# Two-layer transformer trunk with mixed attention and product-key expert lookup

A Trainium2 kernel in raw Bass, and a series of changes to it. Each change is traced through the code, then its result is given.

A Python-built list `STEPS` fixes one order of work for two layers, one prompt block and two sample blocks, and each engine program but SP's walks that list with the same running counts `mm`, `t` and `slot`. TensorE projects into two alternating PSUM banks `mmb` and transposes into `trb`; ScalarE copies them out, raising `mm_free` and `t_free`; VectorE does norms, top-k search and expert arithmetic. Weight tiles stream into a ring `wt` of `WRING` = 3 slots that `load_plan` schedules and `weights()` consumes, guarded by `w_in_slot`. Expert rows are gathered into a ring of `RING` = 15, and `weave` spreads those gathers among the next block's steps. Modulation rows are summed by "madd" steps and broadcast by "row" steps and turned into columns by "cols" steps.

## The inputs

The reference program's inputs, by name, type and shape:

~~~text
x_prompt: float32 [1, 128, 1024]
x_sample: float32 [1, 256, 1024]
c: float32 [1, 1024]
cache_diff_k: float32 [1, 2, 128, 4, 2, 32]
cache_diff_v: float32 [1, 2, 128, 4, 64]
cache_mla_ckv: float32 [1, 2, 128, 128]
cache_mla_krope: float32 [1, 2, 128, 32]
cache_gqa_k: float32 [1, 2, 128, 2, 64]
cache_gqa_v: float32 [1, 2, 128, 2, 64]
c_ctx: float32 [1024]
w_mod: float32 [2, 1024, 6144]
b_mod: float32 [2, 6144]
w_in: float32 [2, 1024, 1952]
diff_lambda: float32 [2, 4, 32]
diff_subln_g: float32 [2, 64]
mla_q_norm_g: float32 [2, 256]
mla_kv_norm_g: float32 [2, 128]
mla_w_uq: float32 [2, 256, 384]
mla_w_ukv: float32 [2, 128, 512]
gqa_q_norm_g: float32 [2, 64]
gqa_k_norm_g: float32 [2, 64]
w_out: float32 [2, 1024, 1024]
ln1_g: float32 [2, 1024]
ln1_b: float32 [2, 1024]
ln2_g: float32 [2, 1024]
ln2_b: float32 [2, 1024]
peer_wq: float32 [2, 1024, 2048]
peer_keys: float32 [2, 8, 2, 128, 128]
peer_u: float32 [2, 16384, 1024]
peer_v: float32 [2, 16384, 1024]
~~~

## The kernel

This version passes the check below. Parts that the changes do not touch are left out, as marked.

~~~python
import itertools
import math
from contextlib import ExitStack
import concourse.bass as bass
from concourse import mybir
F32 = mybir.dt.float32
I32 = mybir.dt.int32
U32 = mybir.dt.uint32
ALU = mybir.AluOpType
ACT = mybir.ActivationFunctionType
X = mybir.AxisListType.X
P = 128
D = 1024
KT = D // P
L = 2
PAST = 128
GRID_W = 64
EPS = 1e-6
ALPHA = (2 * L) ** 0.25
N_EXP = 128 * 128
TOPK = 16
R_HEADS = 8
SLOTS = R_HEADS * TOPK
AQ, AK, AV, CQ, CKV, KR, GQ, GK, GV, WIN = 0, 256, 512, 768, 1024, 1152, 1184, 1696, 1824, 1952
CA_K, CA_V, CA_CKV, CA_KR, CA_GK, CA_GV, CA_N = 0, 256, 512, 640, 672, 800, 928
G_Q, G_K, G_SUB, G_KV, G_CQ, G_N = 0, 64, 128, 192, 320, 576
WT = 2048 + 256
IN_T = 8
IN_C = WIN // IN_T
OUT_T = 4
WQ_T = 8
MOD_T = 4
UQ_N = 384
UKV_N = 512
MATS = 20
SCALE = [32 ** -0.5] * 8 + [96 ** -0.5] * 4 + [64 ** -0.5] * 8
RING = 15
WRING = 3
HALF = SLOTS // 2
PART = SLOTS // 4
TOKS = P // PART
STRIP = PART * PART // TOKS
GELU_C = (2 / math.pi) ** 0.5
RROWS = 2
BLOCKS = {"P": (0,), "S": (1, 2)}
KEYS = {"P": 1, "S": 3}
KV = 3840
AREA = KV + 4224
def lambda_init(l):
    return 0.8 - 0.6 * math.exp(-0.3 * l)
COST = {"mod": 2.8, "madd": 1.3, "cols": 1.5, "ln1": 5.5, "h_t": 2.5, "win": 6.8, "prep": (1.2, 7, 2.6, 3), "k_t": 2, "q_t": 4, "q_rope": 1.5,
        "qm_t": 1, "cache_t": 2, "kv_mla": 5, "heads": 2, "mix": 1, "wout": 3.6, "ln_x": (2.5, 5.2, 2.5),
        "ln_h": 5.2, "route": 1.5, "topk": 4.7, "pick": (4.4, 6.5, 4.4, 6.5), "fin": (1.3, 6.5, 2.5), "idx_t": 1}
def cost_of(x):
    c = COST[x[0]]
    c = c[x[4]] if type(c) is tuple else c
    return c / len(win_pieces(x[1], x[2])) if x[0] == "win" else c
PREP_PIECES = {"P": 2, "S": 4}
HEAD_TURNS = 3
WIN_ORDER = (3, 4, 5, 6, 7, 0, 1, 2)
def ln1_steps(l, s, b):
    return [("ln1", l, s, b, 0), ("h_t", l, s, b, 0)]
def win_pieces(l, s):
    return range(2) if (l, s) == (1, "S") else (len(BLOCKS[s]),)
def win_steps(l, s):
    out = []
    for n in WIN_ORDER:
        out += [("win", l, s, n, j) for j in win_pieces(l, s)]
        if n == 4:
            out += [("prep", l, s, b, 0) for b in BLOCKS[s]]
        if n == 7:
            out += [("prep", l, s, b, i) for b in BLOCKS[s] for i in range(1, max(PREP_PIECES[s] - 1, 2))]
    if s == "S":
        out += [("prep", l, s, b, 3) for b in BLOCKS[s]]
    return out
def key_steps(l, s):
    out = [("k_t", l, s, b, 0) for b in BLOCKS[s]]
    if s == "S":
        out += [("cache_t", l, s, 0, 0)]
    return out + [("kv_mla", l, s, 0, 0)]
def block_steps(l, s, b):
    out = [("q_t", l, s, b, 0), ("q_rope", l, s, b, 0), ("qm_t", l, s, b, 0)]
    out += [("heads", l, s, b, i) for i in range(MATS + HEAD_TURNS)]
    out += [("mix", l, s, b, 0), ("h_t", l, s, b, 1)]
    out += [("wout", l, s, b, n) for n in range(OUT_T)]
    out += [("ln_x", l, s, b, i) for i in range(3)] + [("ln_h", l, s, b, 0), ("h_t", l, s, b, 2)]
    for n in range(WQ_T + 1):
        out += [("route", l, s, b, n)]
        if n >= 2:
            out += [("topk", l, s, b, n - 2)]
        if n - 2 == R_HEADS // 2 - 1:
            out += [("pick", l, s, b, i) for i in (0, 1)]
        if n == WQ_T - 1:
            out += [("idx_t", l, s, b, 0)]
    return out + [("topk", l, s, b, R_HEADS - 1)] + [("pick", l, s, b, i) for i in (2, 3)] + [("idx_t", l, s, b, 1)]
def mod_steps(l, rows_=range(6)):
    return [("mod", l, "", row, c) for row in rows_ for c in range(MOD_T)]
def fill(steps, fillers, after):
    out, todo, due = [], list(fillers), 0
    for x in steps:
        out.append(x)
        due += after.get(x[0], 0)
        out += todo[:int(due)]
        todo, due = todo[int(due):], due % 1
    return out + todo
BEHIND = 4
LEAD = PART + 2 * BEHIND
BLEND = "u" * LEAD + ("vvvv" + "uuuu") * ((SLOTS - LEAD) // 4) + "v" * (SLOTS - (SLOTS - LEAD))
H_BACK = 96
PACE = {"u": 0.5, "v": 1.0}
def weave(l, b, side, beside=()):
    out = []
    cost, done = sum(cost_of(x) for x in side if x not in beside), 0
    count = {"u": 0, "v": 0}
    acts_due = []
    ahead = [0.0] + list(itertools.accumulate(PACE[kind] for kind in BLEND[4:]))
    def gathers_to(n):
        while sum(count.values()) < n:
            at = sum(count.values())
            kind = BLEND[at]
            k = count[kind]
            run = len(BLEND[at:n]) - len(BLEND[at:n].lstrip(kind))
            if kind == "v":
                run = -(-run // 4) * 4
            run = min(run, k // PART * PART + PART - k)
            if kind == "u" and acts_due:
                run = min(run, acts_due[0] - k)
            out.append((kind, l, "", b, (k, run)))
            count[kind] += run
            if acts_due and (count["u"] == acts_due[0] or kind == "v" and count["u"] == SLOTS):
                out.append(("act", l, "", b, acts_due.pop() // PART - 1))
            if kind == "u" and count[kind] % PART == 0:
                out.append(("gelu", l, "", b, count[kind] // PART - 1))
                acts_due.append(count[kind] + BEHIND)
    gathers_to(4)
    for x in side:
        out.append(x)
        done += 0 if x in beside else cost_of(x)
        gathers_to(4 + sum(w <= ahead[-1] * done / cost + 1e-6 for w in ahead[1:]))
    gathers_to(2 * SLOTS)
    return out
def fins(l, b):
    return [("fin", l, "", b, i) for i in range(3)]
def early_mod(x):
    return x[0] == "mod" and (x[1] == 0 or x[3] < 4)
def plan():
# ... lines 147 to 156 left out
    steps += fill(prompt[:mix], mod_steps(0, (2,)) + [("madd", 0, "", 0, 1)] + mod_steps(0, (3, 4)) + rest[:2],
                  {"k_t": 1, "kv_mla": 1, "q_t": 1, "qm_t": 2, "heads": 0.45})
    steps += prompt[mix:project] + [("madd", 0, "", 0, 2), ("cols", 0, "", 0, 1)] + fill(prompt[project:norm], rest[2:7], {"ln_x": 2})
    steps += fill(prompt[norm:cut], rest[7:] + [("madd", 0, "", 0, 3), ("cols", 1, "", 0, 0)], {"route": 1, "pick": 4})
    sample = win_steps(0, "S")
    project = [x for x in sample if x[0] == "win"]
    search = fill(prompt[cut:], project, {"topk": 1, "pick": 2})
    steps += weave(0, 0, search + [x for x in sample if x[0] != "win"] + key_steps(0, "S") + block_steps(0, "S", 1), project)
    steps += weave(0, 1, fins(0, 0) + block_steps(0, "S", 2) + mod_steps(1, (4, 5)) + [("cols", 1, "", 0, 1)])
    steps += weave(0, 2, fins(0, 1) + ln1_steps(1, "P", 0) + win_steps(1, "P") + key_steps(1, "P") + block_steps(1, "P", 0))
    steps += weave(1, 0, fins(0, 2) + ln1_steps(1, "S", 1) + ln1_steps(1, "S", 2) + win_steps(1, "S") + key_steps(1, "S")
                   + block_steps(1, "S", 1))
    steps += weave(1, 1, fins(1, 0) + block_steps(1, "S", 2))
    steps += weave(1, 2, fins(1, 1)) + fins(1, 2)
    return with_h(steps)
def with_h(steps):
    for i in range(3 * L):
        l, b = divmod(i, 3)
        at = next(j for j, x in enumerate(steps) if x[0] == "h_t" and x[1] == l and x[3:] == (b, 2))
        if i > 0:
            was = divmod(i - 1, 3)
            at = max(at, next(j for j, x in enumerate(steps) if x[0] == "v" and (x[1], x[3]) == was and x[4][0] >= H_BACK))
        assert at < steps.index(("u", l, "", b, (0, 4)))
        steps = steps[:at + 1] + [("h_b", l, "", b, 0)] + steps[at + 1:]
    return steps
def rows_wanted(x):
    kind, l, s, b, e = x
    st = {"P": 0, "S": 1}.get(s, int(b > 0))
    return tuple(16 * l + (2 * r + st if r < 6 else 6 + r) for r in
                 {("ln_x", 0): (2,), ("ln_x", 2): (6, 7), ("fin", 0): (5,), ("fin", 2): (8, 9)}.get((kind, e), ()))
def with_rows(steps):
    def after(i, x):
        kind, l, s, b, e = x
        if kind == "fin":
            return i - 2 if e == 0 else steps.index((kind, l, s, b, 0))
        return steps.index({0: ("wout", l, s, b, OUT_T - 2), 2: ("ln_x", l, s, b, 0)}[e])
    put, released = {}, []
    for i, x in enumerate(steps):
        for j in rows_wanted(x):
            mods = [m for m, y in enumerate(steps) if y[0] == "mod" and y[1] == j // 16 and y[3] == j % 16 // 2]
            if mods and early_mod(steps[mods[-1]]):
                mods = [next(m for m, y in enumerate(steps) if y[0] == "madd" and m > mods[-1])]
            at = max([after(i, x)] + mods[-1:]) + 1
            while any(y[0] == "win" and y[4] == 1 and y[2] == "S" for y in steps[at:at + 1]):
                at += 1
            assert at <= i and (len(released) < RROWS or released[-RROWS] < at), (x, j)
            released.append(i)
            put.setdefault(at, []).append(("row", x[1], "", 0, j))
    return [y for i, x in enumerate(steps) for y in put.get(i, []) + [x]]
STEPS = with_rows(plan())
MODS = [x for x in STEPS if x[0] == "mod"]
EARLY = sum(early_mod(x) for x in MODS)
SUMS = sum(x[0] == "madd" for x in STEPS)
MOD_RING = RING // 2
assert all(early_mod(x) for x in MODS[:EARLY])
def route_banks(e, mm):
    return (mm + 1, mm) if e == 1 else (mm, mm + (e < WQ_T))
def banks_used(x):
    kind, l, s, i, e = x
    if early_mod(x):
        return 0, 0
    if kind == "heads":
        return int(e < MATS), int(2 <= e < MATS + 2)
    if kind == "route":
        return (e < WQ_T) + (e > 0), 0
    if kind == "win":
        return int(e == win_pieces(l, s)[-1]), 0
    return {"idx_t": (0, 1), "act": (0, 1), "cond": (0, 1), "mod": (1, 0), "cols": (1, 0), "row": (2, 0), "h_t": (0, 2), "k_t": (0, 2), "q_t": (1, 2), "qm_t": (0, 1),
            "cache_t": (0, 2), "kv_mla": (4 + KEYS.get(s, 0), 0), "wout": (1, 0)}.get(kind, (0, 0))
def walk():
    mm = t = slot = 0
    for x in STEPS:
        yield x, mm, t, slot
        a, b = banks_used(x)
        mm, t = mm + a, t + b
        if x[0] in "uv":
            slot += x[4][1]
GATHERS = [(x[0], (3 * x[1] + x[3]) * SLOTS + x[4][0] + i) for x in STEPS if x[0] in "uv" for i in range(x[4][1])]
def column(i):
    return i // PART * PART + i % 4 * (PART // 4) + i % PART // 4
def load_plan():
    at = list(enumerate(STEPS))
    tiles = []
    for i, (kind, l, s, b, e) in at:
        if kind == "mod" and not early_mod((kind, l, s, b, e)):
            tiles.append([("mod", l, MOD_T * b + e), i, i])
        if kind == "win" and e == win_pieces(l, s)[0]:
            tiles.append([("win", l, b), i, i])
        if kind == "win":
            tiles[-1][2] = i
        if kind == "kv_mla":
            tiles.append([("ukv", l, 0), i, i])
        if kind == "q_t":
            tiles.append([("uq", l, 0), i, i])
        if kind == "wout":
            tiles.append([("wout", l, e), i, i])
        if kind == "route" and e < WQ_T:
            tiles.append([("wq", l, e), i, i + 1])
        if kind == "route" and e > 0:
            tiles[-1 - (e < WQ_T)][2] = i
    out = []
    for n, (what, first, last) in enumerate(tiles):
        issue = tiles[n - WRING][2] + 1 if n >= WRING else 0
        assert issue <= first, (what, issue, first)
        out.append((issue, first, "tile", n, what))
    for l in range(L):
# ... lines 263 to 265 left out
def trunk_program(nc, t_in, t_out):
    with ExitStack() as ctx:
        def sb(name, shape, dt=F32):
            return ctx.enter_context(nc.sbuf_tensor(name, shape, dt))
        def ps(name, shape):
            return ctx.enter_context(nc.psum_tensor(name, shape, F32))
        def sem(name):
            return ctx.enter_context(nc.semaphore(name))
# ... lines 274 to 311 left out
        ob = ps("ob", [P, 512])
        def cut(t, at, shape):
            n = int(math.prod(shape))
            v = t[:, at:at + n]
            if len(shape) == 2:
                v = v.rearrange("p (a b) -> p a b", b=shape[1])
            if len(shape) == 3:
                v = v.rearrange("p (a b c) -> p a b c", b=shape[1], c=shape[2])
            return v
        def proj(b):
            j = max(b - 1, 0)
            return wide[:, j * WIN:(j + 1) * WIN]
        def part(l, b):
            return (3 * l + b) % 2
        def views(first, last, *shapes):
            out, at = [], first
            for shape in shapes:
                out.append(cut(area, at, shape))
                at += int(math.prod(shape))
            assert at <= last, (at, last)
            return out
# ... lines 333 to 344 left out
        def mod_slot(k):
            i = k % MOD_RING
            return expert[:, 2 * i:2 * i + 2, :].rearrange("p a d -> p (a d)")
# ... lines 348 to 395 left out
        def counter():
            seen = {}
            def count(name, n=1):
                seen[name] = seen.get(name, 0) + n
                return seen[name]
            return count
# ... lines 402 to 478 left out
        def _(pe):
# ... lines 480 to 482 left out
            def mm_bank(u):
                if u >= 2:
                    pe.wait_ge(mm_free, u - 1)
                return mmb[u % 2]
            def t_bank(u):
                if u >= 1:
                    pe.wait_ge(t_free, u)
                return trb
            def weights():
                nonlocal tile
                pe.wait_ge(w_in_slot[tile % WRING], 16 * (tile // WRING + 1))
                tile += 1
                return wt[:, (tile - 1) % WRING, :]
            for (kind, l, s, b, e), mm, t, slot in walk():
                B = BLOCKS.get(s, ())
                NB, KB = len(B), KEYS.get(s, 0)
                K = KB * P
# ... lines 500 to 505 left out
                if kind == "mod":
                    k = n("mods") - 1
                    early = early_mod((kind, l, s, b, e))
                    if k == 0:
                        pe.wait_ge(t_free, 1)
                    if early:
                        if sums > 0:
                            pe.wait_ge(mods_summed, sums)
                        pe.wait_ge(mod_landed[k % MOD_RING], 16 * (k // MOD_RING + 1))
                        w, at_c, fresh = mod_slot(k), e * 256, e // 2 not in begun
# ... lines 516 to 520 left out
                    for kt in range(KT):
                        q = 32 * (kt % 4)
                        m = pe.matmul((acc if early else bank)[q:q + 32, at_c:at_c + 256], csp[:, kt, at:at + 32],
                                      w[:, kt * 256:(kt + 1) * 256],
                                      start=fresh and kt < 4, stop=kt >= 4, skip_group_check=True)
                    m.then_inc(mod_full if early else mm_full, 1)
                if kind == "madd":
                    sums += 1
                    begun = set()
                if kind == "cols":
                    pe.wait_ge(mods_summed, sums)
                    if n("mods", 0) > EARLY:
                        pe.wait_ge(mod_added, n("mods", 0) - EARLY)
                    bank = mm_bank(mm)
                    at = 16 * l + 6 * e
                    for kt in range(KT):
                        m = pe.matmul(bank[:, 4 * kt:4 * kt + 4], mods[:, kt * P:(kt + 1) * P], sel[:, at:at + 4],
                                      start=True, stop=True)
                    m.then_inc(mm_full, 1)
                if kind == "row":
                    pe.wait_ge(mods_summed, sums)
                    if n("mods", 0) > EARLY:
                        pe.wait_ge(mod_added, n("mods", 0) - EARLY)
                    for half in range(2):
                        pe.matmul(mm_bank(mm + half)[:], sel[:, e:e + 1].to_broadcast([P, P]),
                                  mods[:, half * 512:half * 512 + 512], start=True, stop=True).then_inc(mm_full, 1)
                if kind == "h_t":
                    pe.wait_ge(tok_ready, n("tok"))
                    src = tok[:]
                    for half in range(2):
                        bank = t_bank(t + half)
                        for q in range(4):
                            c = 4 * half + q
                            m = pe.transpose(bank[:, q * P:(q + 1) * P], src[:, c * P:(c + 1) * P], ident[:])
                        m.then_inc(t_full, 1)
                if kind == "win":
                    pieces = win_pieces(l, s)
                    if e == pieces[0]:
                        if b == WIN_ORDER[0]:
                            pe.wait_ge(t_free, t)
                        win_bank, w_win = mm_bank(mm), weights()
                    for jj in range(NB) if e == NB else (e,):
                        for kt in range(KT):
                            m = pe.matmul(win_bank[:, jj * 256:jj * 256 + IN_C], hT[:, kt, B[jj] * P:(B[jj] + 1) * P],
                                          w_win[:, kt * IN_C:(kt + 1) * IN_C], start=kt == 0, stop=kt == KT - 1)
                    if e == pieces[-1]:
                        m.then_inc(mm_full, 1)
                if kind == "wout":
                    if e == 0:
                        pe.wait_ge(t_free, t)
                    bank = mm_bank(mm)
                    w = weights()
                    for kt in range(KT):
                        m = pe.matmul(bank[:, 0:256], hT[:, kt, b * P:(b + 1) * P], w[:, kt * 256:(kt + 1) * 256],
                                      start=kt == 0, stop=kt == KT - 1)
                    m.then_inc(mm_full, 1)
                if kind == "k_t":
                    pe.wait_ge(prep_done, n("prep"))
                    pe.wait_ge(mm_free, mm)
                    p = proj(b)
# ... lines 581 to 586 left out
                if kind == "q_t":
# ... lines 588 to 597 left out
                    bank = mm_bank(mm)
                    pe.wait_ge(t_free, t + 1)
                    for c in range(2):
                        m = pe.matmul(bank[:, 0:UQ_N], cqT[:, c, :], w[:, c * UQ_N:(c + 1) * UQ_N],
                                      start=c == 0, stop=c == 1)
                    m.then_inc(mm_full, 1)
                if kind == "qm_t":
                    if s == "S":
# ... lines 606 to 620 left out
                if kind == "kv_mla":
                    pe.wait_ge(t_free, t)
                    ukv = weights()[:, 0:UKV_N].rearrange("p (h c) -> p h c", h=4)
                    for h in range(4):
# ... lines 625 to 649 left out
                    def turns(m, u):
                        bank = t_bank(u)
                        pe.wait_ge(mm_free, at_mm[m] + 1)
                        for kb in range(KB):
                            tr = pe.transpose(bank[:, kb * P:(kb + 1) * P], E[:, m % 2, kb * P:(kb + 1) * P], ident[:])
                        tr.then_inc(t_full, 1)
                        at_t[m] = u
                    def values(m, kb):
                        own = kb < NB
                        src = proj(B[kb]) if own else cache
                        if m < 8:
                            c = (AV if own else CA_V) + 64 * (m // 2)
                        elif m < 12:
                            return vm[:, kb, 64 * (m - 8):64 * (m - 7)]
                        else:
                            c = (GV if own else CA_GV) + 64 * ((m - 12) // 4)
                        return src[:, c:c + 64]
# ... lines 667 to 687 left out
                    def queries():
                        bank = mm_bank(at_q)
                        w = weights()
                        for i in range(2):
                            for kt in range(KT):
                                m = pe.matmul(bank[:, i * P:(i + 1) * P], w[:, kt * 256 + i * P:kt * 256 + (i + 1) * P],
                                              hT[:, kt, b * P:(b + 1) * P], start=kt == 0, stop=kt == KT - 1)
                        m.then_inc(mm_full, 1)
                        at_wq[e] = at_q, w
                    def scored():
                        use, w = at_wq[e - 1]
                        bank = mm_bank(at_s)
                        pe.wait_ge(mm_free, use + 1)
                        for i in range(2):
                            m = pe.matmul(bank[:, i * P:(i + 1) * P], qT[:, (e - 1) % 2, i, :],
                                          w[:, 2048 + i * P:2048 + (i + 1) * P], start=True, stop=True)
                        m.then_inc(mm_full, 1)
# ... lines 705 to 749 left out
        def _(act):
            n = counter()
            def link(ins):
                ins.then_inc(a_seq, 1)
                act.wait_ge(a_seq, n("a_seq"))
            def mm_copy(dst, src_of, u):
                act.wait_ge(mm_full, n("mm_full"))
                act.activation(dst, src_of(mmb[u % 2]), ACT.Copy).then_inc(mm_free, 1)
            def weigh(src, buf):
                for q in range(TOKS):
                    rows_ = slice(PART * q, PART * q + PART)
                    act.activation(strip[rows_, buf, :, q:STRIP:32 + TOKS],
                                   src[rows_, q:P:TOKS].rearrange("p (i c) -> p i c", i=4), ACT.Copy).then_inc(strip_part, 1)
                act.wait_ge(strip_part, n("strip_part", TOKS))
                act.sem_inc(strip_ready, 1)
            def t_wait(u):
                act.wait_ge(t_full, n("t_full"))
                return trb
# ... lines 768 to 770 left out
            for (kind, l, s, b, e), mm, t, slot in walk():
                B = BLOCKS.get(s, ())
                NB, KB = len(B), KEYS.get(s, 0)
                K = KB * P
                j = max(b - 1, 0)
                cols = slice(j * P, (j + 1) * P)
                if kind == "cond":
                    bank = t_wait(t)
                    act.wait_ge(mods_zero, 2)
                    act.activation(csp[:, :, 30:32], bank[:, 0:16].rearrange("p (s c) -> p c s", s=2), ACT.Copy
                                   ).then_inc(t_free, 1)
                if (kind, l, b, e) == ("h_t", 0, 1, 0):
                    act.wait_ge(lam_dots, 2 * L)
                    act.activation(small[:, 8:8 + 2 * L], small[:, 0:2 * L], ACT.Exp).then_inc(lam_exp, 1)
                if kind == "mod" and not early_mod((kind, l, s, b, e)):
                    n("mm_full")
# ... lines 787 to 799 left out
                if kind == "h_t" and e != 1:
# ... lines 801 to 803 left out
                    for half in range(2):
                        bank = t_wait(t + half)
                        for q in range(4):
                            kt = 4 * half + q
                            m = act.activation(hT[:, kt, b * P:(b + 1) * P], bank[:, q * P:(q + 1) * P], ACT.Identity,
                                               bias=c[:, kt, st:st + 1], scale=c[:, kt, 2 + st:3 + st])
                        m.then_inc(t_free, 1)
                if kind == "h_t" and e == 1:
                    for half in range(2):
                        bank = t_wait(t + half)
                        act.activation(hT[:, 4 * half:4 * half + 4, b * P:(b + 1) * P],
                                       bank[:].rearrange("p (a c) -> p a c", a=4), ACT.Copy).then_inc(t_free, 1)
                if kind == "win" and e == win_pieces(l, s)[-1]:
                    if b == WIN_ORDER[0] and s == "S":
                        act.wait_ge(kv_stored, n("kv_out", 0))
                    dst = wide[:, 0:NB * WIN].rearrange("p (j c) -> p j c", j=NB)[:, :, b * IN_C:(b + 1) * IN_C]
                    mm_copy(dst, lambda bk: bk[:, 0:NB * 256].rearrange("p (j c) -> p j c", j=NB)[:, :, 0:IN_C], mm)
                if kind == "prep" and e == PREP_PIECES[s] - 1:
                    n("prep_out")
                if kind == "k_t":
                    bank = t_wait(t)
                    act.activation(kdT[:, :, cols], bank[:, 0:256].rearrange("p (a c) -> p a c", a=2), ACT.Copy)
                    act.activation(kgT[:, cols], bank[:, 256:384], ACT.Copy)
                    act.activation(ckvT[:, cols], bank[:, 384:512], ACT.Copy).then_inc(t_free, 1)
                    bank = t_wait(t + 1)
                    for h in range(4):
                        m = act.activation(kmT[64:96, h, cols], bank[64:96, 0:P], ACT.Copy)
                    m.then_inc(t_free, 1)
                if kind == "q_t":
                    routed = n("routed", 2) - 2
# ... lines 834 to 836 left out
                    act.activation(qdT, bank[:, 0:256].rearrange("p (a c) -> p a c", a=2), ACT.Copy, scale=SCALE[0])
                    act.activation(cqT, bank[:, 256:512].rearrange("p (a c) -> p a c", a=2), ACT.Copy).then_inc(t_free, 1)
                    bank = t_wait(t + 1)
                    act.activation(qgT, bank[:].rearrange("p (a c) -> p a c", a=4), ACT.Copy, scale=SCALE[-1]
                                   ).then_inc(t_free, 1)
                    mm_copy(qm, lambda bk: bk[:, 0:UQ_N], mm)
                if kind == "qm_t":
                    bank = t_wait(t)
                    act.activation(qmT[0:96], bank[0:96, :].rearrange("p (a c) -> p a c", a=4), ACT.Copy,
                                   scale=SCALE[8]).then_inc(t_free, 1)
                if kind == "cache_t":
                    kc = slice(2 * P, 3 * P)
                    bank = t_wait(t)
                    act.activation(kdT[:, :, kc], bank[:, 0:256].rearrange("p (a c) -> p a c", a=2), ACT.Copy)
                    act.activation(kgT[:, kc], bank[:, 256:384], ACT.Copy)
                    act.activation(ckvT[:, kc], bank[:, 384:512], ACT.Copy).then_inc(t_free, 1)
                    bank = t_wait(t + 1)
                    for h in range(4):
                        m = act.activation(kmT[64:96, h, kc], bank[64:96, 0:P], ACT.Copy)
                    m.then_inc(t_free, 1)
                if kind == "kv_mla":
                    for h in range(4):
# ... lines 859 to 861 left out
                if kind == "heads":
                    def turned(m, u):
                        bank = t_wait(u)
                        act.activation(ET[:, m % 2, 0:K], bank[:, 0:K], ACT.Copy).then_inc(t_free, 1)
                    if e == 0:
                        at_mm = {}
# ... lines 868 to 887 left out
                    def scored():
                        head = n("head") - 1
                        if head >= 2:
                            act.wait_ge(topk_done, head - 1)
                        mm_copy(rs[:, (e - 1) % 2], lambda bk: bk[:, 0:256].rearrange("p (i c) -> p i c", i=2), at_s)
                    if e == 1:
                        scored()
                    if e < WQ_T:
                        mm_copy(qT[:, e % 2], lambda bk: bk[:, 0:256].rearrange("p (i c) -> p i c", i=2), at_q)
                    if e > 1:
                        scored()
                if kind == "pick" and e % 2 == 1:
                    act.wait_ge(gate_diff, n("gate"))
                    half = gate[:, part(l, b), e // 2 * SLOTS // 2:(e // 2 + 1) * SLOTS // 2]
                    act.activation(half, half, ACT.Exp).then_inc(gate_exp, 1)
                if kind == "idx_t":
                    if e == 0 and 3 * l + b >= 2:
                        act.wait_ge(slot_done, SLOTS * (3 * l + b - 1))
                    bank = t_wait(t)
                    for q in range(TOKS):
                        rows_ = slice(PART * q, PART * q + PART)
                        m = act.activation(eidx_t[rows_, part(l, b), HALF * e:HALF * e + HALF],
                                           bank[rows_, q:2 * P:TOKS], ACT.Copy, bias=1.0)
                    m.then_inc(t_free, 1)
                if kind == "gelu":
                    act.wait_ge(tanh_in, 4 * (3 * l + b) + e + 1)
                    act.activation(gelu[:, 1, :], gelu[:, 0, :], ACT.Tanh).then_inc(tanh_out, 1)
                if kind == "act":
# ... lines 916 to 919 left out
                    if use >= 2:
                        act.wait_ge(slot_done, PART * (use - 1))
                    weigh(bank, e % 2)
                    act.sem_inc(t_free, 1)
            act.wait_ge(kv_stored, n("kv_out", 0))
        @block.vector
        def _(v):
            n = counter()
            def link(ins):
                ins.then_inc(v_seq, 1)
                v.wait_ge(v_seq, n("v_seq"))
            def inv_sqrt(dst, src, scale):
                w = src.shape[-1]
                link(v.tensor_scalar(newton[:, 0:w], src, scale, EPS, ALU.mult, ALU.add))
                newton_steps(dst)
            def newton_steps(dst):
                w = dst.shape[-1]
                val, t = newton[:, 0:w], newton[:, 12:12 + w]
                link(v.tensor_scalar(t.bitcast(U32), val.bitcast(U32), 1, None, ALU.logical_shift_right))
                link(v.tensor_scalar(dst.bitcast(U32), t.bitcast(U32), -1.0, float(0x5F3759DF), ALU.mult, ALU.add))
                for _ in range(3):
                    link(v.tensor_tensor(t, dst, dst, ALU.mult))
                    link(v.scalar_tensor_tensor(out=t, in0=t, scalar=-0.5, in1=val, op0=ALU.mult, op1=ALU.mult))
                    link(v.scalar_tensor_tensor(out=dst, in0=t, scalar=1.5, in1=dst, op0=ALU.add, op1=ALU.mult))
            def normed(dst, src):
                for c in range(2):
                    link(v.bn_stats(small[:, 16 + 6 * c:22 + 6 * c], src[:, c * 512:(c + 1) * 512]))
                link(v.bn_aggr(small[:, 28:30], small[:, 16:28]))
                inv_sqrt(small[:, 30:31], small[:, 29:30], 1.0)
                link(v.tensor_scalar(dst, src, small[:, 28:29], small[:, 30:31], ALU.subtract, ALU.mult))
            def squares(p, c0, c1, dst):
                link(v.tensor_tensor_reduce(t1[:, 0:c1 - c0], p[:, c0:c1], p[:, c0:c1], 1.0, 0.0,
                                            ALU.mult, ALU.add, dst))
            def rms(p, c0, c1, g0, l, scale):
                link(v.scalar_tensor_tensor(out=p[:, c0:c1], in0=p[:, c0:c1], scalar=scale,
                                            in1=gain[:, l, g0:g0 + c1 - c0], op0=ALU.mult, op1=ALU.mult))
            def head_squares(p, heads):
                w = heads * 64
                link(v.tensor_tensor(t1[:, 0:w], p, p, ALU.mult))
                link(v.tensor_reduce(small[:, 34:34 + heads], t1[:, 0:w].rearrange("p (h d) -> p h d", d=64), X, ALU.add))
            def head_rms(p, heads, gains):
                p3 = p.rearrange("p (h d) -> p h d", d=64)
                link(v.tensor_tensor(p3, p3, small[:, 34:34 + heads].unsqueeze(2).to_broadcast([P, heads, 64]), ALU.mult))
                for h0, h1, g in gains:
                    link(v.tensor_tensor(p3[:, h0:h1], p3[:, h0:h1], g.unsqueeze(1).to_broadcast([P, h1 - h0, 64]),
                                         ALU.mult))
            def rotate(p3, groups, half, table):
                w = 2 * half
                cos, sin = table[:, 0:w], table[:, w:2 * w]
# ... lines 969 to 975 left out
                link(v.tensor_tensor(p3, a, c, ALU.add))
            def row():
                k = n("row") - 1
                v.wait_ge(mm_free, at_row[k] + 2)
                return rows[:, k % RROWS, :]
# ... lines 981 to 998 left out
            def lambdas():
                v.wait_ge(const_in, 16 * N_CONST)
                for l in range(L):
                    for i in range(2):
                        v.tensor_tensor_reduce(t1[:, 64 * l + 32 * i:64 * l + 32 * i + 32],
                                               dlam[:, l, 64 * i:64 * i + 32], dlam[:, l, 64 * i + 32:64 * i + 64], 1.0,
                                               0.0, ALU.mult, ALU.add, small[:, 2 * l + i:2 * l + i + 1]
                                               ).then_inc(lam_dots, 1)
                    link(v.tensor_scalar(gain[:, l, G_SUB:G_KV], gain[:, l, G_SUB:G_KV], 1.0 - lambda_init(l), None,
                                         ALU.mult))
            def lambda_ends():
                v.wait_ge(lam_exp, 1)
                for l in range(L):
                    link(v.tensor_scalar(neglam[:, l:l + 1], small[:, 9 + 2 * l:10 + 2 * l],
                                         small[:, 8 + 2 * l:9 + 2 * l], -lambda_init(l), ALU.subtract, ALU.add))
            full = 0
            for (kind, l, s, b, e), mm, t, slot in walk():
                B = BLOCKS.get(s, ())
                NB, KB = len(B), KEYS.get(s, 0)
                K = KB * P
                p = proj(b) if kind == "prep" else None
                full += banks_used((kind, l, s, b, e))[0] if kind != "heads" else 0
                if kind == "mod" and not early_mod((kind, l, s, b, e)):
                    k = n("late") - 1
                    cs_ = slice(e * 256, e * 256 + 256)
                    v.wait_ge(mm_full, full)
                    if k > 0:
                        v.wait_ge(mod_added, k)
# ... lines 1027 to 1029 left out
                if kind == "madd":
                    v.wait_ge(mod_full, n("early", 0))
                    if full > 0:
                        v.wait_ge(mm_full, full)
                    v.tensor_tensor(mods[:], mods[:], acc[:], ALU.add).then_inc(mods_summed, 1)
                    v.wait_ge(mods_summed, n("sums"))
                if kind == "row":
                    at_row.append(mm)
# ... lines 1038 to 1041 left out
                if kind == "ln1":
                    v.wait_ge(t_free, t)
                    if l == 0:
                        v.wait_ge(x_in if b > 0 else xp_in, 32 if b > 0 else 16)
                    normed(tok[:], x[:, b, :])
                    v.sem_inc(tok_ready, 1)
                    n("tok")
                if kind == "win" and e == win_pieces(l, s)[-1]:
                    at_win[b] = mm
                if kind == "prep":
                    if e != 2:
                        v.wait_ge(mm_free, at_win[{0: 4, 1: 7, 3: 2}[e]] + 1)
                    at = 58 + 2 * max(b - 1, 0)
                    two = small[:, at:at + 2]
# ... lines 1056 to 1113 left out
                if kind == "ln_x":
                    y = tok[:]
                    if e == 0:
                        v.wait_ge(mm_free, mm)
                        link(v.tensor_tensor(y, y, row(), ALU.mult))
                        link(v.scalar_tensor_tensor(out=y, in0=x[:, b, :], scalar=ALPHA, in1=y,
                                                    op0=ALU.mult, op1=ALU.add))
                        v.sem_inc(rows_used, 1)
                    if e == 1:
                        normed(y, y)
                    if e == 2:
                        link(v.tensor_tensor(y, y, row(), ALU.mult))
                        link(v.tensor_tensor(x[:, b, :], y, row(), ALU.add))
                        v.sem_inc(rows_used, 2)
                if kind == "ln_h":
                    normed(tok[:], x[:, b, :])
                    v.sem_inc(tok_ready, 1)
                    n("tok")
                if kind == "route" and e > 0:
# ... lines 1133 to 1159 left out
                if kind == "pick":
# ... lines 1161 to 1164 left out
                    if e == 0 and at_idx_t is not None:
                        v.wait_ge(t_free, at_idx_t + 1)
                    if i == 0:
                        v.tensor_copy(i16f[:, h0:h0 + nh],
# ... lines 1169 to 1179 left out
                    if i == 1:
# ... lines 1181 to 1184 left out
                        link(v.tensor_scalar(e1[:, sl], e1[:, sl], 256.0, float(2 * l * N_EXP), ALU.mult, ALU.add))
                        link(v.scalar_tensor_tensor(out=e1[:, sl], in0=e2[:, sl], scalar=2.0, in1=e1[:, sl],
                                                    op0=ALU.mult, op1=ALU.add))
                        link(v.tensor_copy(eidx[:, part(l, b), sl], e1[:, sl]))
                        for q in range(2):
                            c = h0 * TOPK + PART * q
                            v.tensor_copy(e1_each[:, TOKS * c:TOKS * (c + PART)].rearrange("p (i c) -> p i c", i=TOKS),
                                          e1[:, c:c + PART].unsqueeze(1).to_broadcast([P, TOKS, PART]))
                        sums = small[:, 54:54 + nh]
                        v.wait_ge(gate_exp, n("gate"))
                        link(v.tensor_reduce(sums, g3, X, ALU.add))
                        link(v.reciprocal(sums, sums))
                        link(v.scalar_tensor_tensor(out=g3, in0=g3, scalar=0.5,
                                                    in1=sums.unsqueeze(2).to_broadcast([P, nh, TOPK]),
                                                    op0=ALU.mult, op1=ALU.mult))
                        v.sem_inc(idx_ready, 1)
                if kind == "u":
                    k0, cnt = e
                    if k0 == 0:
                        v.wait_ge(h_placed, KT * (3 * l + b + 1))
                    for k in range(k0, k0 + cnt):
                        g = slot + k - k0
                        r = g % RING
# ... lines 1208 to 1214 left out
                if kind == "gelu":
                    v.wait_ge(dot_ready, SLOTS * (3 * l + b) + PART * (e + 1))
                    link(v.tensor_tensor(poly, xs, xs, ALU.mult))
                    link(v.tensor_scalar(poly, poly, 0.044715 * GELU_C, GELU_C, ALU.mult, ALU.add))
                    v.tensor_tensor(poly, poly, xs, ALU.mult).then_inc(tanh_in, 1)
                if kind == "act":
                    if at_act_t is not None:
                        v.wait_ge(t_free, at_act_t + 1)
                    at_act_t = t
                    v.wait_ge(tanh_out, use + 1)
# ... lines 1225 to 1230 left out
                if kind == "fin":
                    z = tmp[:, 0:D]
                    if e == 0:
                        r = row()
                        v.wait_ge(slot_done, SLOTS * (3 * l + b + 1))
                        v.tensor_tensor(z, acc[:], r, ALU.mult).then_inc(acc_read, 1)
                        v.wait_ge(acc_read, n("acc"))
                        v.sem_inc(rows_used, 1)
                    if e == 1:
                        link(v.scalar_tensor_tensor(out=z, in0=x[:, b, :], scalar=ALPHA, in1=z,
                                                    op0=ALU.mult, op1=ALU.add))
                        normed(z, z)
                    if e == 2:
                        link(v.tensor_tensor(z, z, row(), ALU.mult))
                        link(v.tensor_tensor(x[:, b, :], z, row(), ALU.add))
                        v.sem_inc(rows_used, 2)
                        if l == L - 1:
                            v.sem_inc(y_ready, 1)
N_CONST = 4
_OUTS = (("y_prompt", (P, D)), ("y_sample", (2 * P, D)), ("diff_k", (L, P, 256)), ("diff_v", (L, P, 256)),
         ("mla_ckv", (L, P, 128)), ("mla_krope", (L, P, 32)), ("gqa_k", (L, P, 128)), ("gqa_v", (L, P, 128)))
def _tiled(w, width):
    import numpy as np
    layers, rows, cols = w.shape
    v = w.reshape(layers, rows // P, P, cols // width, width)
    return np.ascontiguousarray(v.transpose(0, 3, 2, 1, 4)).reshape(layers, cols // width, P, rows // P * width)
# ... lines 1257 to 1268 left out
def kernel(x_prompt, x_sample, c, cache_diff_k, cache_diff_v, cache_mla_ckv, cache_mla_krope,
# ... lines 1270 to 1275 left out
    A = np.asarray
# ... lines 1277 to 1283 left out
    arrays = {
        "ident": np.eye(P, dtype=np.float32),
        "iota": np.tile(np.arange(TOPK, dtype=np.float32), (P, 1)),
# ... lines 1287 to 1306 left out
    t_in = {k: nc.dram_tensor(f"in_{k}", v.shape, F32, kind="ExternalInput").ap() for k, v in arrays.items()}
    t_out = {k: nc.dram_tensor(f"out_{k}", shape, F32, kind="ExternalOutput").ap() for k, shape in _OUTS}
# ... lines 1309 to 1316 left out
~~~

## The check

Each version is built for the chip and then run in the instruction-level simulator with its race detector on. The run must end, and the outputs must be finite and agree with the reference within bounds. A version can fail by a data race (a PSUM bank conflict among them), a semaphore race, a deadlock, NaN or inf, wrong values, a read of memory that it has not written, or a refusal by the build. The simulator fills memory that was never written with NaN and refuses most reads of bytes that still belong to an earlier tile.

## Change 1, to the kernel above

~~~diff
--- before.py
+++ after.py
@@ -50,7 +50,8 @@
     return 0.8 - 0.6 * math.exp(-0.3 * l)
 COST = {"mod": 2.8, "madd": 1.3, "cols": 1.5, "ln1": 5.5, "h_t": 2.5, "win": 6.8, "prep": (1.2, 7, 2.6, 3), "k_t": 2, "q_t": 4, "q_rope": 1.5,
         "qm_t": 1, "cache_t": 2, "kv_mla": 5, "heads": 2, "mix": 1, "wout": 3.6, "ln_x": (2.5, 5.2, 2.5),
-        "ln_h": 5.2, "route": 1.5, "topk": 4.7, "pick": (4.4, 6.5, 4.4, 6.5), "fin": (1.3, 6.5, 2.5), "idx_t": 1}
+        "ln_h": 5.2, "route": 1.5, "topk": 4.7, "pick": (4.4, 6.5, 4.4, 6.5), "fin": (1.3, 6.5, 2.5), "idx_t": 1, "exp": 0.3,
+        "gates": 0.7}
 def cost_of(x):
     c = COST[x[0]]
     c = c[x[4]] if type(c) is tuple else c
@@ -91,8 +92,9 @@
         if n - 2 == R_HEADS // 2 - 1:
             out += [("pick", l, s, b, i) for i in (0, 1)]
         if n == WQ_T - 1:
-            out += [("idx_t", l, s, b, 0)]
-    return out + [("topk", l, s, b, R_HEADS - 1)] + [("pick", l, s, b, i) for i in (2, 3)] + [("idx_t", l, s, b, 1)]
+            out += [("idx_t", l, s, b, 0), ("exp", l, s, b, 0), ("gates", l, s, b, 0)]
+    out += [("topk", l, s, b, R_HEADS - 1)] + [("pick", l, s, b, i) for i in (2, 3)]
+    return out + [("exp", l, s, b, 1), ("idx_t", l, s, b, 1), ("gates", l, s, b, 1)]
 def mod_steps(l, rows_=range(6)):
     return [("mod", l, "", row, c) for row in rows_ for c in range(MOD_T)]
 def fill(steps, fillers, after):
@@ -160,7 +162,7 @@
     steps += fill(prompt[norm:cut], rest[7:] + [("madd", 0, "", 0, 3), ("cols", 1, "", 0, 0)], {"route": 1, "pick": 4})
     sample = win_steps(0, "S")
     project = [x for x in sample if x[0] == "win"]
-    search = fill(prompt[cut:], project, {"topk": 1, "pick": 2})
+    search = fill(prompt[cut:], project, {"route": 0.7, "topk": 1.5})
     steps += weave(0, 0, search + [x for x in sample if x[0] != "win"] + key_steps(0, "S") + block_steps(0, "S", 1), project)
     steps += weave(0, 1, fins(0, 0) + block_steps(0, "S", 2) + mod_steps(1, (4, 5)) + [("cols", 1, "", 0, 1)])
     steps += weave(0, 2, fins(0, 1) + ln1_steps(1, "P", 0) + win_steps(1, "P") + key_steps(1, "P") + block_steps(1, "P", 0))
@@ -896,9 +898,9 @@
                         mm_copy(qT[:, e % 2], lambda bk: bk[:, 0:256].rearrange("p (i c) -> p i c", i=2), at_q)
                     if e > 1:
                         scored()
-                if kind == "pick" and e % 2 == 1:
+                if kind == "exp":
                     act.wait_ge(gate_diff, n("gate"))
-                    half = gate[:, part(l, b), e // 2 * SLOTS // 2:(e // 2 + 1) * SLOTS // 2]
+                    half = gate[:, part(l, b), e * HALF:(e + 1) * HALF]
                     act.activation(half, half, ACT.Exp).then_inc(gate_exp, 1)
                 if kind == "idx_t":
                     if e == 0 and 3 * l + b >= 2:
@@ -1188,16 +1190,21 @@
                         link(v.tensor_copy(eidx[:, part(l, b), sl], e1[:, sl]))
                         for q in range(2):
                             c = h0 * TOPK + PART * q
-                            v.tensor_copy(e1_each[:, TOKS * c:TOKS * (c + PART)].rearrange("p (i c) -> p i c", i=TOKS),
-                                          e1[:, c:c + PART].unsqueeze(1).to_broadcast([P, TOKS, PART]))
-                        sums = small[:, 54:54 + nh]
-                        v.wait_ge(gate_exp, n("gate"))
-                        link(v.tensor_reduce(sums, g3, X, ALU.add))
-                        link(v.reciprocal(sums, sums))
-                        link(v.scalar_tensor_tensor(out=g3, in0=g3, scalar=0.5,
-                                                    in1=sums.unsqueeze(2).to_broadcast([P, nh, TOPK]),
-                                                    op0=ALU.mult, op1=ALU.mult))
+                            m = v.tensor_copy(
+                                e1_each[:, TOKS * c:TOKS * (c + PART)].rearrange("p (i c) -> p i c", i=TOKS),
+                                e1[:, c:c + PART].unsqueeze(1).to_broadcast([P, TOKS, PART]))
+                        link(m)
                         v.sem_inc(idx_ready, 1)
+                if kind == "gates":
+                    nh = R_HEADS // 2
+                    g3 = gate[:, part(l, b), e * HALF:(e + 1) * HALF].rearrange("p (h k) -> p h k", h=nh)
+                    sums = small[:, 54:54 + nh]
+                    v.wait_ge(gate_exp, n("gate"))
+                    link(v.tensor_reduce(sums, g3, X, ALU.add))
+                    link(v.reciprocal(sums, sums))
+                    link(v.scalar_tensor_tensor(out=g3, in0=g3, scalar=0.5,
+                                                in1=sums.unsqueeze(2).to_broadcast([P, nh, TOPK]),
+                                                op0=ALU.mult, op1=ALU.mult))
                 if kind == "u":
                     k0, cnt = e
                     if k0 == 0:
~~~

The change moves the gate exponential and normalisation out of "pick" into "exp" and "gates" steps, and spreads the sample projections after "route" and "topk". Two things are to be checked: whether `load_plan` records each "wq" tile's true last use when "win" tiles lie between routes, and whether `gate_diff` and `gate_exp` order every access to each half of `gate`.

`fill` accrues 0.7 after a route and 1.5 after a topk, 2.2 per pair, so two "win" steps stand between successive routes `e` and `e + 1` of the tail. For e < 7 the tiles run "wq" e as k, "win" as k + 1 and k + 2, "wq" e + 1 as k + 3. At the later route, `tiles[-1 - (e < WQ_T)][2] = i` hits tile k + 2, so tile k keeps its provisional last use `i + 1`, although `scored()` in route e + 1 still reads its keys at columns 2048 to 2303.

On `gate`, ACT's Exp of a half waits on `gate_diff` and "gates" waits on `gate_exp`, one of each per half, so that place holds.

With `WRING` = 3, tile k + 3 loads into tile k's slot. For `e > 1` ACT copies `at_q` before `at_s`, so `queries()` comes first and its `weights()` awaits that load. `scored()` then multiplies the old head's query by the new head's keys. Every access is ordered, so no race shows; that head's experts are chosen from wrong scores.

Verdict: it gives wrong values.

Result: the version gave wrong values.

~~~text
output 0 (1, 128, 1024): relative error 4.484e-02 (under 2e-2 is asked for); farthest at (0, 44, 734): -1.0505796670913696 for -1.7051920890808105
output 1 (1, 256, 1024): relative error 5.268e-04 (under 2e-2 is asked for); farthest at (0, 138, 763): 0.028812022879719734 for -0.027925925329327583
output 2 (1, 2, 128, 4, 2, 32): relative error 1.889e-02 (under 2e-2 is asked for); farthest at (0, 1, 74, 3, 1, 17): -0.40835025906562805 for -0.24856096506118774
output 3 (1, 2, 128, 4, 64): relative error 1.874e-02 (under 2e-2 is asked for); farthest at (0, 1, 74, 3, 35): 1.9877707958221436 for 1.801490068435669
output 4 (1, 2, 128, 128): relative error 1.832e-02 (under 2e-2 is asked for); farthest at (0, 1, 52, 2): 3.05741024017334 for 3.5308635234832764
[cut]
~~~

## Change 2, to the kernel above

~~~diff
--- before.py
+++ after.py
@@ -50,7 +50,8 @@
     return 0.8 - 0.6 * math.exp(-0.3 * l)
 COST = {"mod": 2.8, "madd": 1.3, "cols": 1.5, "ln1": 5.5, "h_t": 2.5, "win": 6.8, "prep": (1.2, 7, 2.6, 3), "k_t": 2, "q_t": 4, "q_rope": 1.5,
         "qm_t": 1, "cache_t": 2, "kv_mla": 5, "heads": 2, "mix": 1, "wout": 3.6, "ln_x": (2.5, 5.2, 2.5),
-        "ln_h": 5.2, "route": 1.5, "topk": 4.7, "pick": (4.4, 6.5, 4.4, 6.5), "fin": (1.3, 6.5, 2.5), "idx_t": 1}
+        "ln_h": 5.2, "route": 1.5, "topk": 4.7, "pick": (4.4, 6.5, 4.4, 6.5), "fin": (1.3, 6.5, 2.5), "idx_t": 1, "exp": 0.3,
+        "gates": 0.7}
 def cost_of(x):
     c = COST[x[0]]
     c = c[x[4]] if type(c) is tuple else c
@@ -91,8 +92,9 @@
         if n - 2 == R_HEADS // 2 - 1:
             out += [("pick", l, s, b, i) for i in (0, 1)]
         if n == WQ_T - 1:
-            out += [("idx_t", l, s, b, 0)]
-    return out + [("topk", l, s, b, R_HEADS - 1)] + [("pick", l, s, b, i) for i in (2, 3)] + [("idx_t", l, s, b, 1)]
+            out += [("idx_t", l, s, b, 0), ("exp", l, s, b, 0), ("gates", l, s, b, 0)]
+    out += [("topk", l, s, b, R_HEADS - 1)] + [("pick", l, s, b, i) for i in (2, 3)]
+    return out + [("exp", l, s, b, 1), ("idx_t", l, s, b, 1), ("gates", l, s, b, 1)]
 def mod_steps(l, rows_=range(6)):
     return [("mod", l, "", row, c) for row in rows_ for c in range(MOD_T)]
 def fill(steps, fillers, after):
@@ -160,7 +162,12 @@
     steps += fill(prompt[norm:cut], rest[7:] + [("madd", 0, "", 0, 3), ("cols", 1, "", 0, 0)], {"route": 1, "pick": 4})
     sample = win_steps(0, "S")
     project = [x for x in sample if x[0] == "win"]
-    search = fill(prompt[cut:], project, {"topk": 1, "pick": 2})
+    search, todo = [], list(project)
+    for x in prompt[cut:]:
+        search.append(x)
+        room = {4: 1, 5: 1, 6: 3, 7: 3}.get(x[4], 0) if x[0] == "topk" else 0
+        search += todo[:room]
+        todo = todo[room:]
     steps += weave(0, 0, search + [x for x in sample if x[0] != "win"] + key_steps(0, "S") + block_steps(0, "S", 1), project)
     steps += weave(0, 1, fins(0, 0) + block_steps(0, "S", 2) + mod_steps(1, (4, 5)) + [("cols", 1, "", 0, 1)])
     steps += weave(0, 2, fins(0, 1) + ln1_steps(1, "P", 0) + win_steps(1, "P") + key_steps(1, "P") + block_steps(1, "P", 0))
@@ -253,7 +260,7 @@
         if kind == "route" and e < WQ_T:
             tiles.append([("wq", l, e), i, i + 1])
         if kind == "route" and e > 0:
-            tiles[-1 - (e < WQ_T)][2] = i
+            next(y for y in reversed(tiles) if y[0] == ("wq", l, e - 1))[2] = i
     out = []
     for n, (what, first, last) in enumerate(tiles):
         issue = tiles[n - WRING][2] + 1 if n >= WRING else 0
@@ -896,9 +903,9 @@
                         mm_copy(qT[:, e % 2], lambda bk: bk[:, 0:256].rearrange("p (i c) -> p i c", i=2), at_q)
                     if e > 1:
                         scored()
-                if kind == "pick" and e % 2 == 1:
+                if kind == "exp":
                     act.wait_ge(gate_diff, n("gate"))
-                    half = gate[:, part(l, b), e // 2 * SLOTS // 2:(e // 2 + 1) * SLOTS // 2]
+                    half = gate[:, part(l, b), e * HALF:(e + 1) * HALF]
                     act.activation(half, half, ACT.Exp).then_inc(gate_exp, 1)
                 if kind == "idx_t":
                     if e == 0 and 3 * l + b >= 2:
@@ -941,12 +948,25 @@
                     link(v.tensor_tensor(t, dst, dst, ALU.mult))
                     link(v.scalar_tensor_tensor(out=t, in0=t, scalar=-0.5, in1=val, op0=ALU.mult, op1=ALU.mult))
                     link(v.scalar_tensor_tensor(out=dst, in0=t, scalar=1.5, in1=dst, op0=ALU.add, op1=ALU.mult))
-            def normed(dst, src):
+            def moments(src):
                 for c in range(2):
                     link(v.bn_stats(small[:, 16 + 6 * c:22 + 6 * c], src[:, c * 512:(c + 1) * 512]))
                 link(v.bn_aggr(small[:, 28:30], small[:, 16:28]))
-                inv_sqrt(small[:, 30:31], small[:, 29:30], 1.0)
+                val, t, y = newton[:, 0:1], newton[:, 12:13], small[:, 30:31]
+                link(v.tensor_scalar(val, small[:, 29:30], EPS, -2.0 ** 26, ALU.add, ALU.mult))
+                link(v.tensor_scalar(t.bitcast(U32), val.bitcast(U32), 1, None, ALU.logical_shift_right))
+                link(v.tensor_scalar(y.bitcast(U32), t.bitcast(U32), -1.0, float(0x5F3759DF + (1 << 30)), ALU.mult, ALU.add))
+                for three in (3.0, 12.0, 768.0):
+                    link(v.scalar_tensor_tensor(out=t, in0=y, scalar=y, in1=val, op0=ALU.mult, op1=ALU.mult))
+                    link(v.scalar_tensor_tensor(out=y, in0=t, scalar=three, in1=y, op0=ALU.add, op1=ALU.mult))
+            def normed(dst, src):
+                moments(src)
                 link(v.tensor_scalar(dst, src, small[:, 28:29], small[:, 30:31], ALU.subtract, ALU.mult))
+            def affine(dst, z, gain_row, bias_row):
+                link(v.scalar_tensor_tensor(out=z, in0=z, scalar=small[:, 28:29], in1=gain_row(), op0=ALU.subtract,
+                                            op1=ALU.mult))
+                link(v.scalar_tensor_tensor(out=dst, in0=z, scalar=small[:, 30:31], in1=bias_row(), op0=ALU.mult,
+                                            op1=ALU.add))
             def squares(p, c0, c1, dst):
                 link(v.tensor_tensor_reduce(t1[:, 0:c1 - c0], p[:, c0:c1], p[:, c0:c1], 1.0, 0.0,
                                             ALU.mult, ALU.add, dst))
@@ -1120,10 +1140,9 @@
                                                     op0=ALU.mult, op1=ALU.add))
                         v.sem_inc(rows_used, 1)
                     if e == 1:
-                        normed(y, y)
+                        moments(y)
                     if e == 2:
-                        link(v.tensor_tensor(y, y, row(), ALU.mult))
-                        link(v.tensor_tensor(x[:, b, :], y, row(), ALU.add))
+                        affine(x[:, b, :], y, row, row)
                         v.sem_inc(rows_used, 2)
                 if kind == "ln_h":
                     normed(tok[:], x[:, b, :])
~~~

The change splits out the gate steps, re-places the sample projections, looks up "wq" tiles by name, and replaces `normed` in "ln_x" with `moments` and `affine`. Two things are to be checked: whether the negated, scaled seed and the constants 3, 12 and 768 yield the inverse square root, and whether `small[:, 28:31]` survives from "ln_x" piece 1 to piece 2.

With a = variance + `EPS`, `val` is -2^26·a. Its sign bit becomes 2^30 after the shift, which `1 << 30` cancels, and the factor 2^26 leaves y near 2^-13/sqrt(a). With r for y without its power of two, the three values of t are then -1, -4 and -256 times a·r², and 3, 12, 768 are three times those scales, so y passes 2^-12, 2^-9 and ends at 1/sqrt(a). In the lines shown, `small[:, 28:31]` is written only by `moments`, which no step between "ln_x" 1 and 2 calls.

The exponential left "pick" on ACT, but on DVE "pick" keeps `v.wait_ge(gate_exp, n("gate"))`, and "gates" has no branch. `block_steps` puts "pick" 1 behind route 5 and "exp" 0 behind route 7.

DVE in "pick" 1 needs `gate_exp` 1 from ACT's "exp" 0. Before that, ACT needs the `mm_full` increment of layer 1's "cols". PE's "cols" needs `mods_summed` 4. The fourth "madd", a closing filler of `prompt[norm:cut]`, follows "pick" 1 on DVE, which never reaches it. The circle is closed.

Verdict: it deadlocks.

Result: the version deadlocked.

~~~text
DeadlockException: Deadlock detected!
simulate(): machine quiescent with 10 timeline(s) still parked — deadlock:
  Core 0: ACT waits for PE, PE waits for DVE, DVE waits for ACT.
  Core 0: ACT is stuck at I-13426 (Activation, kernel.py:764): mm_full (Sem121) is 37 and must be >= 38. PE I-7494 (Matmult, kernel.py:544) would add 1, but comes 8 instructions after I-7486, where PE is stuck; 228 more instructions would add to it.
  Core 0: PE is stuck at I-7486 (EventSemaphore, just before kernel.py:544): mods_summed (Sem118) is 3 and must be >= 4. DVE I-15422 (TensorTensor, kernel.py:1054) would add 1, but comes 5 instructions after I-15413, where DVE is stuck.
[cut]
~~~

## Change 3, to the kernel above

~~~diff
--- before.py
+++ after.py
@@ -48,7 +48,7 @@
 AREA = KV + 4224
 def lambda_init(l):
     return 0.8 - 0.6 * math.exp(-0.3 * l)
-COST = {"mod": 2.8, "madd": 1.3, "cols": 1.5, "ln1": 5.5, "h_t": 2.5, "win": 6.8, "prep": (1.2, 7, 2.6, 3), "k_t": 2, "q_t": 4, "q_rope": 1.5,
+COST = {"mod": 2.8, "madd": 1.3, "cols": 1.5, "ln1": 5.5, "h_t": 2.5, "win": 3.4, "prep": (1.2, 7, 2.6, 3), "k_t": 2, "q_t": 4, "q_rope": 1.5,
         "qm_t": 1, "cache_t": 2, "kv_mla": 5, "heads": 2, "mix": 1, "wout": 3.6, "ln_x": (2.5, 5.2, 2.5),
         "ln_h": 5.2, "route": 1.5, "topk": 4.7, "pick": (4.4, 6.5, 4.4, 6.5), "fin": (1.3, 6.5, 2.5), "idx_t": 1}
 def cost_of(x):
~~~

The change halves the "win" entry of `COST`, which shifts where `weave` places gathers among the side steps. Two things are to be checked: whether the new order satisfies the assertions in `with_h`, `with_rows` and `load_plan`, and whether buffers shared by gathers and side steps are ordered by semaphore counts that follow the new order on every engine.

`cost_of` is read only by `weave`, and in `weave(0, 0, ...)` the projections are `beside` and count zero. So only the weaves holding layer 1's "win" steps move. There the order of `side` is fixed and `gathers_to` only shifts gathers, with their "gelu" and "act" steps, between its steps. `with_h` anchors `h_b` on an "h_t" and a "v" that both lie before the end of one weave, and `("u", l, "", b, (0, 4))` opens the next. `with_rows` anchors on "wout", "ln_x" and "fin" in unchanged order. Gathers hold no weight tile, so tiles keep their order and tile n - 3 still ends before tile n.

PE, ACT and DVE all iterate `walk()` over this one list. `slot` gives the ring index `g % RING` in the gathers' actual order. "act" counts one `t`, `t_bank(u)` waits for `t_free` u, and each use of `trb` raises `t_free` once. "idx_t" waits `SLOTS * (3 * l + b - 1)` on `slot_done`, gathers that an earlier weave completed. Every threshold follows the shifted list.

Verdict: it passes the check.

Result: the version passed the check.

## Change 4, to the kernel above

~~~diff
--- before.py
+++ after.py
@@ -240,10 +240,8 @@
     for i, (kind, l, s, b, e) in at:
         if kind == "mod" and not early_mod((kind, l, s, b, e)):
             tiles.append([("mod", l, MOD_T * b + e), i, i])
-        if kind == "win" and e == win_pieces(l, s)[0]:
+        if kind == "win":
             tiles.append([("win", l, b), i, i])
-        if kind == "win":
-            tiles[-1][2] = i
         if kind == "kv_mla":
             tiles.append([("ukv", l, 0), i, i])
         if kind == "q_t":
~~~

The change makes `load_plan` append a weight tile for every "win" step, including each piece of a split projection, with that step as its last use. Two things are to be checked: whether the planned tiles match the tensor engine's `weights()` calls one for one, and whether the `wt` slot behind `w_win` stays unwritten until the final piece has read it.

PE calls `weights()` only under `if e == pieces[0]`, so layer 1's sample projections take eight tiles. `load_plan` now appends one per piece, sixteen: tile k is column block 3, k + 1 is block 3 again, k + 2 and k + 3 are both block 4. PE's second call would therefore take tile k + 1 and project block 4 with block 3's weights.

The slot breaks sooner, because the load of tile k + 3 is planned ahead of that call. Tile k + 3 shares tile k's slot, and its issue step is tile k's last use plus one. That last use is now piece 0, so the load belongs to the step right behind it. PE awaits load k in piece 0, but piece 0 raises nothing: the projection's one increment is `m.then_inc(mm_full, 1)` at `pieces[-1]`. No count that SP waits for before it issues the load of tile k + 3 shows that load k has landed.

The Trainium skill, "DMA: Bandwidth & Descriptors", states that one queue does not order two DMAs. The second write into `wt` is unordered against the first, and against piece 1's reads of `w_win`.

Verdict: it fails with a data race.

Result: the version failed with a data race.

~~~text
RaceCondition: Single-core race (core 0)
WRITE(wt) without proper synchronization with prior op WRITE(wt) that updates w_in_slot0 to 480, but this WRITE only waited on w_in_slot0 >= 464. Both are SDMA packets (numbered per (queue, engine) ring, over the whole run, in the order their producers registered them): prior is packets on HWDGE queue of SP (qSPDynamicHW) engines 0,1,2,3,4,5,6,7,8,9,10,11,12,13,14,15 (#104 on engine 0); current is packets on HWDGE queue of SP (qSPDynamicHW) engines 0,1,2,3,4,5,6,7,8,9,10,11,12,13,14,15 (#107 on engine 0): same ring (engine 0), but no packet from #104 up to (not including) #107 carries DMB or W [cut]
[cut]
~~~
